# A change to a kernel

A Trainium2 kernel in raw Bass. Each change is traced through the code before it is run; then its result is given, and at the end why.

## The inputs

From the reference program:

~~~python
D_MODEL = 1024
BATCH = 1
SEQ = 256
DEPTH = 2
N_META = 16
Q_BLOCK = 128
ROPE_THETA = 500000.0
RMS_EPS = 1e-6
MLA_HEADS = 8
MLA_NOPE = 64
MLA_ROPE = 32
MLA_V = 64
MLA_Q_RANK = 384
MLA_KV_RANK = 256
DIFF_HEADS = 4
DIFF_DH = 64
DIFF_ROPE = DIFF_DH // 4
D_FF = -(-(8 * D_MODEL) // (3 * 256)) * 256
COL_Q_LAT = MLA_Q_RANK
COL_KV_LAT = MLA_KV_RANK
COL_K_ROPE = MLA_ROPE
COL_DIFF_Q = DIFF_HEADS * 2 * DIFF_DH
COL_DIFF_K = DIFF_HEADS * 2 * DIFF_DH
COL_DIFF_V = DIFF_HEADS * 2 * DIFF_DH
COL_GATE_A = D_MODEL
COL_GATE_B = D_MODEL
IN_COLS = COL_Q_LAT + COL_KV_LAT + COL_K_ROPE + COL_DIFF_Q + COL_DIFF_K + COL_DIFF_V + COL_GATE_A + COL_GATE_B
kernel_name = "hybrid_mla_diffattn_gated_block"
_drawn_inputs = setup_inputs
def setup_inputs(seed: int = 0) -> dict:
    key = jax.random.key(seed)
    ks = jax.random.split(key, 20)
    f32 = jnp.float32
    def w(k, shape, fan_in):
        return jax.random.normal(k, shape, f32) * (fan_in ** -0.5)
    def gain(k, shape):
        return 1.0 + 0.02 * jax.random.normal(k, shape, f32)
    return {
        "x": jax.random.normal(ks[0], (BATCH, SEQ, D_MODEL), f32),
        "meta_tokens": jax.random.normal(ks[1], (N_META, D_MODEL), f32),
        "norm_mix_pre": gain(ks[2], (DEPTH, D_MODEL)),
        "norm_mix_post": gain(ks[3], (DEPTH, D_MODEL)),
        "norm_ffn_pre": gain(ks[4], (DEPTH, D_MODEL)),
        "norm_ffn_post": gain(ks[5], (DEPTH, D_MODEL)),
        "w_in": w(ks[6], (DEPTH, D_MODEL, IN_COLS), D_MODEL),
        "mla_q_norm": gain(ks[7], (DEPTH, MLA_Q_RANK)),
        "mla_kv_norm": gain(ks[8], (DEPTH, MLA_KV_RANK)),
        "mla_w_uq": w(ks[9], (DEPTH, MLA_Q_RANK, MLA_HEADS * (MLA_NOPE + MLA_ROPE)), MLA_Q_RANK),
        "mla_w_ukv": w(ks[10], (DEPTH, MLA_KV_RANK, MLA_HEADS * (MLA_NOPE + MLA_V)), MLA_KV_RANK),
        "w_o_mla": w(ks[11], (DEPTH, MLA_HEADS * MLA_V, D_MODEL), MLA_HEADS * MLA_V),
        "diff_lambda": 0.1 * jax.random.normal(ks[12], (DEPTH, 4, DIFF_DH), f32),
        "diff_subln": gain(ks[13], (DEPTH, 2 * DIFF_DH)),
        "w_o_diff": w(ks[14], (DEPTH, DIFF_HEADS * 2 * DIFF_DH, D_MODEL), DIFF_HEADS * 2 * DIFF_DH),
        "w_out": w(ks[15], (DEPTH, D_MODEL, D_MODEL), D_MODEL),
        "w_gate_up": w(ks[16], (DEPTH, D_MODEL, 2 * D_FF), D_MODEL),
        "w_down": w(ks[17], (DEPTH, D_FF, D_MODEL), D_FF),
    }
def setup_inputs(seed=0):
    import zlib
    import numpy as np
    out = dict(_drawn_inputs(seed))
    spreads = {}
    factors = {'norm_ffn_post': 3.379,
     'mla_q_norm': 8.0,
     'mla_kv_norm': 7.302,
     'diff_lambda': 8.0,
     'diff_subln': 7.788}
    for name, (base, spread) in spreads.items():
        noise = np.random.default_rng([zlib.crc32(name.encode()), seed]).standard_normal(out[name].shape)
        drawn = base * np.exp(spread * noise) if base else spread * noise
        out[name] = __import__('jax').numpy.asarray(drawn.astype(out[name].dtype))
    for name, factor in factors.items():
        out[name] = (out[name] * factor).astype(out[name].dtype)
    return out
~~~

## The kernel

This version passes the check below. Parts that the changes do not touch are left out, as marked.

~~~python
import concourse.bass as bass
from concourse import mybir
from contextlib import ExitStack
import math
import numpy as np
P = 128
D_MODEL, SEQ, DEPTH, N_META = 1024, 256, 2, 16
TOK = SEQ + N_META
MLA_HEADS, NOPE, ROPE, MLA_V = 8, 64, 32, 64
Q_RANK, KV_RANK = 384, 256
DIFF_HEADS, DIFF_DH = 4, 64
DIFF_ROPE = DIFF_DH // 4
# ... lines 13 to 15 left out
DIFF_SCALE = 1.0 / math.sqrt(DIFF_DH)
LAM_INIT = [0.8 - 0.6 * math.exp(-0.3 * l) for l in range(DEPTH)]
MASKED = -1e30
# ... lines 19 to 31 left out
B0, B1, A0, A1 = 0, 272, 272, 416
# ... lines 33 to 36 left out
UNITS = DIFF_HEADS + MLA_HEADS
MAPS = 2 * DIFF_HEADS + MLA_HEADS
PRODUCTS = DIFF_HEADS + MLA_HEADS // 2
def first_map(u):
    return 2 * u if u < DIFF_HEADS else u + DIFF_HEADS
MOVED = range(DIFF_HEADS, UNITS - 2)
SENDS = 4
FETCHES = 2
def moved_to(l, u):
    return len(MOVED) * l + u - MOVED[0] + 1
def pair_moved_to(l, u):
    return len(MOVED) // 2 * l + (u - MOVED[0]) // 2 + 1
def turned_to(l, u):
    return (UNITS - len(MOVED)) * l + (u if u < MOVED[0] else u - len(MOVED)) + 1
# ... lines 51 to 58 left out
PE_ADDS = {POST_MIX, POST_FFN, NORMS + POST_MIX, NORMS + POST_FFN}
LAST_NORM = NORMS * DEPTH - 1
CHUNKS = {PRE_MIX: KC, NQ: QC, NKV: KVC, POST_MIX: KC, PRE_FFN: KC, POST_FFN: KC}
# ... lines 62 to 69 left out
G_MIXPRE, G_MIXPOST, G_FFNPRE, G_FFNPOST, G_Q, G_KV, G_SUB = 0, 8, 16, 24, 32, 35, 37
# ... lines 71 to 81 left out
class Plan:
    def __init__(self):
# ... lines 84 to 105 left out
        self.bank, self.before = [], []
        last = {}
# ... lines 108 to 120 left out
        for l in range(DEPTH):
            for k in range(NORMS):
                if k in CHUNKS and (l or k != PRE_MIX):
                    K = l * NORMS + k
                    self.sq0[K], self.add0[K] = s, a
                    for c in range(1, CHUNKS[k]):
                        last = c == CHUNKS[k] - 1 and K in PE_ADDS
# ... lines 128 to 130 left out
                        users.append(("sum", K) if last else ("add", a))
                    s += CHUNKS[k]
def build_trunk(nc: bass.Bass, xT, x_rows, first_weights, weights, lam_in, consts, gain_rows, out):
    f32, f32r, bf16 = mybir.dt.float32, mybir.dt.float32r, mybir.dt.bfloat16
    ALU, ACT, AX = mybir.AluOpType, mybir.ActivationFunctionType, mybir.AxisListType
    plan = Plan()
    ctx = ExitStack()
    with ctx:
# ... lines 139 to 146 left out
        (w_raw, w_hi, w_lo, x_sb, hh, hl, y, rstd_h, rstd_q, acc, sq, rc_d, rs_d, rc_q, rs_q,
         cst, identb, maskb, small, pm_room, tres), at = place(base, [
# ... lines 149 to 151 left out
            ("rstd_h", [P, TOK], f32), ("rstd_q", [P, TOK], f32), ("acc", [P, 2, TOK], f32), ("sq", [P, 2, TOK], f32),
            ("rcos_d", [P, TOK], f32), ("rsin_d", [P, TOK], f32), ("rcos_q", [P, TOK], f32),
            ("rsin_q", [P, TOK], f32),
            ("cst", [P, C_ALL - 512 + 128], f32), ("identb", [P, P], bf16), ("maskb", [P, P], bf16),
            ("small", [P, 80], f32), ("pm_room", [P, 2, TOK], f32),
            ("tres", [P, TOK], f32)])
        (head_rstd,), _ = place(base + 4 * ((RAW + 2 * RING) * SLOT + GAIN_COLS + 4 * KC * TOK + 6 * TOK), [("head_rstd", [P, DIFF_HEADS * TOK], f32)])
        (e_second,), _ = place(base + 4 * ((RAW + 2 * RING) * SLOT + GAIN_COLS + 4 * KC * TOK + 2 * TOK), [("e_second", [P, 2, A1], f32)])
        assert _ <= base + 4 * ((RAW + 2 * RING) * SLOT + GAIN_COLS + 4 * KC * TOK + 6 * TOK)
        key_rotary_slots = [plan.slot[l, "lat", 5] for l in range(DEPTH)]
        kr_low, kr_sum = pm_room[0:ROPE, 0, :], pm_room[64:96, 1, :]
        lat_tmp_at = at - 4 * 3 * TOK
# ... lines 164 to 169 stand in the diff
            ("v_tok", [P, 3, 1024], f32), ("gates", [P, 16, TOK], f32)])
        gates_last_at = at - 4 * TOK
        k_t = nc.alloc_sbuf_tensor_at("k_t", [P, MLA_HEADS, TOK], f32, offset=base + 4 * ((RAW + 2 * RING) * SLOT + GAIN_COLS + 3 * KC * TOK))
        lat_at = at
        (lat_hi, lat_lo), at = place(lat_at, [("lat_hi", [P, QC + KVC, TOK], f32r), ("lat_lo", [P, QC + KVC, TOK], f32r)])
        (e_t, pt, ptm), _ = place(lat_at, [("e_t", [P, 2, E_COLS], f32), ("pt", [P, 2, N_META + PT_COLS], f32), ("ptm", [P, UNITS, 16], f32)])
        assert _ <= at
        v_at = at
        (kv_t, dv_t), at = place(v_at, [("kv_t", [P, MLA_HEADS, TOK], f32), ("dv_t", [P, DIFF_HEADS, TOK], f32)])
        (am_hi, am_lo, od), _ = place(v_at, [("am_hi", [P, 4, TOK], f32r), ("am_lo", [P, 4, TOK], f32r),
                                             ("od", [P, DIFF_HEADS, TOK], f32)])
        assert _ <= at
        (b_t,), at = place(at, [("b_t", [P, 4, TOK], f32)])
        (pt_a,), _ = place(base + 4 * ((RAW + 2 * RING) * SLOT + GAIN_COLS + 4 * KC * TOK + 6 * TOK), [("pt_a", [P, 2, N_META + PT_COLS], f32)])
        (pt_b0,), _ = place(lat_at + 4 * (2 * E_COLS + 2 * (N_META + PT_COLS) + 16 * UNITS), [("pt_b0", [P, N_META + PT_COLS], f32)])
        assert _ <= lat_at + 4 * 10 * TOK
        (pt_b1,), _ = place(lat_tmp_at + 4 * TOK, [("pt_b1", [P, N_META + PT_COLS], f32)])
        moved = nc.dram_tensor("moved", (DEPTH * len(MOVED) * A1, P), f32).ap()
        (pm,), _ = place(lat_tmp_at, [("pm", [16, 3, 256], f32)])
        (maskmb,), _ = place(gates_last_at, [("maskmb", [16, 256], bf16)])
# ... lines 190 to 192 left out
        (w_first,), _ = place(att0, [("w_first", [P, FIRST * SLOT], f32)])
        (x_tok, x_sq), _ = place(att0 + 4 * 16 * TOK, [("x_tok", [P, 3, D_MODEL], f32), ("x_sq", [P, 3, D_MODEL], f32)])
        dqk_at = att0 + 4 * MLA_HEADS * TOK
        (od_hi, od_lo), _ = place(dqk_at, [("od_hi", [P, 4, TOK], f32r), ("od_lo", [P, 4, TOK], f32r)])
        (ff_hi, ff_lo, gbuf, ubuf, sbuf_, pbuf), _ = place(att0, [
            ("ff_hi", [P, FC, TOK], f32r), ("ff_lo", [P, FC, TOK], f32r), ("gbuf", [P, 2, TOK], f32),
            ("ubuf", [P, 2, TOK], f32), ("sbuf", [P, 2, TOK], f32), ("pbuf", [P, 2, TOK], f32)])
        (gain_bc, r_tok), _ = place(_, [("gain_bc", [P, D_MODEL], f32), ("r_tok", [P, 2, D_MODEL], f32)])
        assert _ <= nc.sbuf_usable_end
        (o_tok, o_sq), _ = place(base + 4 * ((RAW + 2 * RING) * SLOT + GAIN_COLS + KC * TOK), [("o_tok", [P, 2, D_MODEL], f32), ("o_sq", [P, 2, D_MODEL], f32)])
        assert _ <= base + 4 * ((RAW + 2 * RING) * SLOT + GAIN_COLS + 3 * KC * TOK)
# ... lines 204 to 216 left out
        mx = [small[:, 56 + 4 * i:60 + 4 * i] for i in range(2)]
        sm = [small[:, 64 + 4 * i:68 + 4 * i] for i in range(2)]
# ... lines 219 to 223 left out
        pscale, nscale = small[:, 32:35], small[:, 36:38]
# ... lines 225 to 231 left out
        ps = [ctx.enter_context(nc.psum_tensor(f"bank{i}", [P, 512], f32)) for i in range(8)]
        def sem(name):
            return ctx.enter_context(nc.semaphore(name))
        piece_in = [sem(f"piece_in{q}") for q in range(len(PIECES))]
        rows_in, row_squared = sem("rows_in"), sem("row_squared")
        piece_hi, piece_lo = sem("piece_hi"), sem("piece_lo")
        raw_in = [sem(f"raw_in{i}") for i in range(RAW)]
        x_in = [sem(f"x_in{q}") for q in range(5)]
        id_in, tables_in, mask_in, lam_loaded, out_done = (sem(n) for n in ("id_in", "tables_in", "mask_in", "lam_loaded", "out_done"))
        hi_ready, lo_ready = sem("hi_ready"), sem("lo_ready")
        pe_done, tile_free, act_free = sem("pe_done"), sem("tile_free"), sem("act_free")
        dve_step = sem("dve_step")
        warm_ready, const_ready, lam_ready, lam_exp = sem("warm_ready"), sem("const_ready"), sem("lam_ready"), sem("lam_exp")
        sq_ready, sq_added = sem("sq_ready"), sem("sq_added")
        norm_sum, norm_std, norm_rec, norm_bc, norm_ready = (sem(n) for n in ("norm_sum", "norm_std", "norm_rec", "norm_bc", "norm_ready"))
        r_ready, h_hi, h_lo = sem("r_ready"), sem("h_hi_ready"), sem("h_lo_ready")
        lat_ready_hi = sem("lat_hi_ready")
        rope_in, rope_done, kr_ready, kr_copied = sem("rope_in"), sem("rope_done"), sem("kr_ready"), sem("kr_copied")
        k_copied, q_placed = sem("k_copied"), sem("q_placed")
        v_ready, v_copied = sem("v_ready"), sem("v_copied")
        v_padded, probs_padded = sem("v_padded"), sem("probs_padded")
# ... lines 253 to 258 stand in the diff
        pt_ready, pt_copied, pv_ready, out_hi, out_copied = (sem(n) for n in ("pt_ready", "pt_copied", "pv_ready", "out_hi", "out_copied"))
        eps_ready = sem("eps_ready")
        od_summed = sem("od_summed")
        od_squared, od_ready, od_hi_ready, od_lo_ready = sem("od_squared"), sem("od_ready"), sem("od_hi_ready"), sem("od_lo_ready")
        sig_ready, mix_ready, mix_hi, mix_lo = sem("sig_ready"), sem("mix_ready"), sem("mix_hi"), sem("mix_lo")
        gain_rows_in, r_turned, r_tok_ready = sem("gain_rows_in"), sem("r_turned"), sem("r_tok_ready")
        r_sent = sem("r_sent")
        o_done, o_summed, o_biased, o_rooted, o_scaled, o_inverse, o_ready = (
            sem(n) for n in ("o_done", "o_summed", "o_biased", "o_rooted", "o_scaled", "o_inverse", "o_ready"))
        silu_done, ff_prod, ff_hi_ready, ff_lo_ready = sem("silu_done"), sem("ff_prod"), sem("ff_hi_ready"), sem("ff_lo_ready")
# ... lines 269 to 274 left out
        def bank_of(t):
            return plan.bank[t]
# ... lines 277 to 280 left out
            return DIFF_HEADS * (TOK - T0(l)) // 32
        def maps_of(u):
            if u < DIFF_HEADS:
                return [(4, e_t[:, u % 2, :], 0), (5, e_second[:, u % 2, :], 2)]
            return [(4 + u % 2, e_t[:, u % 2, :], 0)]
        def probs_of(u):
            if u not in MOVED:
                return pt[:, u % 2, :]
            return pt_a[:, u % 2, :] if (u - MOVED[0]) // 2 % 2 == 0 else (pt_b0, pt_b1)[u % 2][:, :]
        def moved_rows(l, u):
            return moved[(moved_to(l, u) - 1) * A1:moved_to(l, u) * A1, :]
        def T0(l):
            return 0 if l < DEPTH - 1 else N_META
        def boundary_from(b):
            return N_META if b >= 2 * DEPTH - 1 else 0
        @block.sync
        def _(sp):
# ... lines 298 to 303 left out
            for i, (a, b) in enumerate(PIECES):
# ... lines 305 to 322 left out
            for l in range(DEPTH):
                d0 = plan.slot[l, "down", 0]
                end = d0 if l < DEPTH - 1 else plan.slots
                def send_probs(u):
                    sp.wait_ge(probs_turned, moved_to(l, u))
# ... lines 328 to 330 left out
                def fetch_probs(u):
# ... lines 332 to 335 left out
                    if moved_to(l, u) > 1:
                        sp.wait_ge(probs_landed, 16 * FETCHES * (moved_to(l, u) - 1))
                    sp.wait_ge(probs_sent[u % 2], 16 * SENDS * pair_moved_to(l, u))
                    p, rows = probs_of(u), moved_rows(l, u)
                    sp.dma_start(p[:, N_META + T_B0:].rearrange("p (c q) -> p c q", c=2)[:, :, 0:P], rows[B0:B0 + 2 * P, :].rearrange("(c k) q -> k c q", c=2)).then_inc(probs_landed, 16)
                    sp.dma_start(p[:, N_META + T_A0:N_META + T_A0 + P], rows[A0:A0 + P, :]).then_inc(probs_landed, 16)
# ... lines 342 to 375 left out
        def _(act):
# ... lines 377 to 388 left out
            def square(K, c, src, t0):
# ... lines 390 to 393 left out
                else:
                    if plan.sq_free[K, c]:
                        how, value = plan.sq_free[K, c]
                        act.wait_ge(sq_added if how == "add" else norm_sum, value)
# ... lines 398 to 407 left out
            def latent_eps(K):
                act.wait_ge(norm_std, K + 1)
                act.activation(eps_h, std[K % 2][:, 0:len(CH)], ACT.Square, scale=math.sqrt(EPS)).then_inc(eps_ready, 1)
            def latent(l, i):
# ... lines 412 to 414 left out
                if l and i == 0:
                    act.wait_ge(pt_ready, turned_to(0, UNITS - 1))
                    act.wait_ge(probs_landed, 16 * FETCHES * moved_to(0, MOVED[-1]))
                square(K, i if i < QC else i - QC, ps[bank_of(t)][:, c0:TOK], c0)
                act.activation(lat_hi[:, i, c0:], ps[bank_of(t)][:, c0:TOK], ACT.Copy,
                               scale=gain[:, l, G_Q + i:G_Q + i + 1]).then_inc(lat_ready_hi, 1)
            def root(K, bank, width, t0, heads=1, col=0):
# ... lines 422 to 425 left out
                act.activation(std[K % 2][:, 0:n], ps[bank][:, col:col + n], ACT.Sqrt, bias=eps, scale=1.0 / width).then_inc(norm_std, 1)
            def boundary(b, K, g, l):
                t0 = boundary_from(b)
                for c in range(KC):
                    act.wait_ge(r_ready, KC * (b - 1) + c + 1)
                    act.activation(hh[:, c, t0:], r[:, c, t0:], ACT.Copy, scale=gain[:, l, g + c:g + c + 1]).then_inc(h_hi, 1)
# ... lines 432 to 437 left out
            def first_hi(*chunks):
                for c in chunks:
                    act.wait_ge(x_in[X_OF[c]], 16)
                    act.activation(hh[:, c, :], r[:, c, :], ACT.Copy, scale=gain[:, 0, G_MIXPRE + c:G_MIXPRE + c + 1]).then_inc(h_hi, 1)
# ... lines 442 to 467 left out
            for c in (1, 0):
                n = CH[c][1] - CH[c][0]
                act.activation(x_sq[0:n, c, :], x_tok[0:n, c, :], ACT.Square, accum_out=x_sum[0:n, c:c + 1]).then_inc(row_squared, 1)
            split(FIRST + 3)
            act.wait_ge(row_squared, len(CH))
            act.activation(std[0][:, 0:len(CH)], x_sum, ACT.Sqrt, bias=eps, scale=1.0 / D_MODEL).then_inc(norm_std, 1)
            latent_eps(PRE_MIX)
            latent(0, 4)
            for l in range(DEPTH):
# ... lines 477 to 495 left out
                act.activation(k_t[64:96, :, :], krope[64:96, None, :].to_broadcast([32, MLA_HEADS, TOK]), ACT.Copy).then_inc(kr_ready, 1)
# ... lines 497 to 510 left out
                def v_evac(g):
                    act.wait_ge(v_ready, 3 * l + g + 1)
                    if g == 0:
                        act.wait_ge(v_padded, l + 1)
                    for c, (a, b) in enumerate(KEYS):
                        n = b - a
                        if g == 0:
                            act.activation(v_tok[0:n, c, 0:512], ps[4 + c][0:n, :], ACT.Copy).then_inc(v_copied, 1)
# ... lines 519 to 532 stand in the diff
                        return
                    act.wait_ge(pv_ready, PRODUCTS * l + products_to(u))
                    if u < DIFF_HEADS:
                        act.activation(od[:, u, t0:], ps[7][:, t0:TOK], ACT.Copy).then_inc(out_copied, 1)
                        return
                    act.activation(am_hi[:, (u - DIFF_HEADS) // 2, t0:], ps[7][:, t0:TOK], ACT.Copy).then_inc(out_hi, 1)
                def fetch_edges(u):
                    if u == MOVED[0]:
                        act.wait_ge(edges_padded, l + 1)
                    if u >= MOVED[0] + 4:
                        act.wait_ge(pv_ready, PRODUCTS * l + products_to(u - 4))
                    if moved_to(l, u) > 1:
                        act.wait_ge(edges_landed, 16 * 2 * (moved_to(l, u) - 1))
                    act.wait_ge(probs_sent[u % 2], 16 * SENDS * pair_moved_to(l, u))
                    for at, row in ((T_A1, A0 + P), (T_B2, B0 + 2 * P)):
                        act.dma_start(probs_of(u)[0:16, N_META + at:N_META + at + 16], moved_rows(l, u)[row:row + 16, P - 16:]).then_inc(edges_landed, 16)
                def pt_evac(u):
                    if u in MOVED:
                        return
                    act.wait_ge(pt_ready, turned_to(l, u))
                    b = u % 2
                    act.activation(pt[:, b, N_META:], ps[6][:, 0:PT_COLS], ACT.Copy).then_inc(pt_copied, 1)
                for i in range(16):
                    u = i - 4
                    if u < 0:
                        split(S("gate") + i + HI_AHEAD)
                        if i < 3:
# ... lines 560 to 564 left out
                            if i == 1 and l == 0:
                                act.wait_ge(lam_ready, 1)
                                act.activation(lam_e, lamp, ACT.Exp).then_inc(lam_exp, 1)
                        elif l == 0:
                            act.wait_ge(meta_shift, 1)
                            act.activation(pm[:, 1, 0:128], pm[:, 0, 0:128], ACT.Exp, scale=pscale[0:16, 2:3])
                            act.activation(pm[:, 1, 128:256], pm[:, 0, 128:256], ACT.Exp, scale=DIFF_SCALE).then_inc(meta_exp, 1)
# ... lines 572 to 575 left out
                    if 2 <= u < DIFF_HEADS + 2:
                        hi_out(u - 2)
                    elif u - 4 in MOVED:
                        hi_out(u - 4)
                    split(S("gate") + i + HI_AHEAD)
                    if u - 2 in MOVED:
                        fetch_edges(u - 2)
                    if u == 0 and l == 0:
                        act.wait_ge(meta_pt, 1)
                        act.wait_ge(probs_padded, 1)
                        act.activation(ptm[0:16, :, :], ps[7][0:16, 256:256 + 16 * UNITS].rearrange("p (a b) -> p a b", a=UNITS), ACT.Copy).then_inc(meta_copied, 1)
                    if u == UNITS - 1:
                        act.activation(idle_act, eps, ACT.Sqrt)
                    if u == 5:
# ... lines 590 to 600 stand in the diff
                    emptied(act, TL("gate") + 4 * q + 3)
                    act.activation(gates[:, 4 * q:4 * q + 4, t0:], gates[:, 4 * q:4 * q + 4, t0:], ACT.Sigmoid).then_inc(sig_ready, 1)
                def heads_hi(a, b):
                    for d in range(a, b):
                        act.wait_ge(od_ready, DIFF_HEADS * l + d + 1)
                        act.activation(od_hi[:, d, t0:], od[:, d, t0:], ACT.Copy, scale=gsub[:, l:l + 1]).then_inc(od_hi_ready, 1)
# ... lines 607 to 686 left out
            for c in range(2):
                for n in range(2):
                    act.wait_ge(o_done, 2 * c + n + 1)
                    act.activation(o_sq[:, c, n * HALF:(n + 1) * HALF], ps[4 + 2 * c + n][:, :], ACT.Square,
                                   accum_out=o_sum[:, 2 * c + n:2 * c + n + 1]).then_inc(o_summed, 1)
                act.wait_ge(o_summed, 2 * c + 2)
                act.wait_ge(o_biased, c + 1)
                act.activation(o_std[:, c:c + 1], o_sum[:, 2 * c + 1:2 * c + 2], ACT.Sqrt, bias=o_bias[:, c:c + 1], scale=1.0 / D_MODEL).then_inc(o_rooted, 1)
        @block.gpsimd
        def _(pool):
            def sum_squares(K, t0):
                for c in range(1, CHUNKS[K % NORMS] - (K in PE_ADDS)):
# ... lines 699 to 701 left out
                    pool.tensor_tensor(acc[:, K % 2, t0:], acc[:, K % 2, t0:], sq[:, plan.sq_place[K, c], t0:], ALU.add).then_inc(sq_added, 1)
            def rope_add(l, i, dst, src):
# ... lines 704 to 708 left out
                pool.tensor_tensor(dst, dst, src, ALU.add).then_inc(rope_done, 1)
            def constants_cast():
# ... lines 711 to 713 left out
                pool.tensor_copy(identb[:, :], ident)
                pool.tensor_copy(maskb[:, :], stage[:, 0, 0:P])
                pool.tensor_copy(maskmb[:, 0:128], stage[0:16, 0, 128:256])
                pool.tensor_copy(maskmb[:, 128:256], stage[0:16, 1, 0:128]).then_inc(const_ready, 1)
            for l in range(DEPTH):
                t0, K0 = T0(l), NORMS * l
                sum_squares(K0 + NQ, t0)
                sum_squares(K0 + NKV, 0)
                if l == 0:
                    constants_cast()
# ... lines 724 to 729 stand in the diff
                pool.wait_ge(pe_done, plan.tile_done[plan.tile[l, "ukv", MLA_HEADS - 1]])
                rope_add(l, 2, dqk[:, 4:8, :], rot["dk"])
                rope_add(l, 3, q_rot[:, :, t0:], rot["uq"][:, :, t0:])
                pool.wait_ge(rope_done, 4 * (l + 1))
                if l == 0:
                    pool.memset(ptm[:, :, :], 0.0)
                pool.memset(e_t[:, :, A1:E_COLS], 0.0).then_inc(probs_padded, 1)
                if l == 0:
                    pool.wait_ge(meta_copied, 1)
                else:
                    emptied(pool, plan.tile[l, "ukv", MLA_HEADS - 1])
                for p in (probs_of(MOVED[0]), probs_of(MOVED[1]), pt_b0, pt_b1):
                    ins = pool.memset(p[:, N_META + T_A1:].rearrange("p (c q) -> p c q", q=16)[:, ::(T_B2 - T_A1) // 16, :], 0.0)
                ins.then_inc(edges_padded, 1)
                if l == 0:
                    for u in range(UNITS):
                        if u - (2 if u not in MOVED else 4) in (0, 1, 4, 5):
                            pool.wait_ge(pv_ready, products_to(u - (2 if u not in MOVED else 4)))
                        if u >= UNITS - 2:
                            pool.wait_ge(pv_ready, DIFF_HEADS)
                        pool.tensor_copy(probs_of(u)[:, 0:N_META], ptm[:, u, :]).then_inc(meta_placed, 1)
                pool.wait_ge(norm_bc, K0 + NDIFF + 1)
                for d in range(DIFF_HEADS):
                    w = TOK - t0
                    pool.tensor_tensor(od[:, d, t0:], head_rstd[:, d * w:(d + 1) * w], od[:, d, t0:], ALU.mult).then_inc(od_ready, 1)
                for m in range(KC):
                    emptied(pool, plan.tile[l, "ob", m])
                    pool.tensor_tensor(gates[:, 8 + m, t0:], gates[:, 8 + m, t0:], gates[:, m, t0:], ALU.add).then_inc(mix_ready, 1)
                sum_squares(K0 + POST_MIX, t0)
                sum_squares(K0 + PRE_FFN, t0)
                def product(j, i=None):
# ... lines 761 to 767 left out
                    pool.tensor_tensor(pbuf[:, j % 2, t0:], sbuf_[:, j % 2, t0:], ubuf[:, j % 2, t0:], ALU.mult).then_inc(ff_prod, 1)
# ... lines 769 to 777 left out
        def _(dve):
            steps = [0]
            def step(ins):
                steps[0] += 1
                ins.then_inc(dve_step, 1)
                return steps[0]
            def after(v):
                dve.wait_ge(dve_step, v)
# ... lines 786 to 802 left out
            def take(K, bank, dst, t0):
                dve.wait_ge(norm_bc, K + 1)
                dve.tensor_copy(dst[:, t0:], ps[bank][:, 64 + t0:64 + TOK]).then_inc(norm_ready, 1)
            def evac(t, dst, factor, rows=slice(0, P), t0=0):
                dve.wait_ge(pe_done, plan.tile_done[t])
                dve.tensor_tensor(dst, ps[bank_of(t)][rows, t0:TOK], factor, ALU.mult).then_inc(tile_free, 1)
            def lo_part(b, c, g, l, t0):
                dve.wait_ge(h_hi, KC * b + c + 1)
                dve.scalar_tensor_tensor(out=hl[:, c, t0:], in0=r[:, c, t0:], scalar=gain[:, l, g + c:g + c + 1],
                                         in1=hh[:, c, t0:].bitcast(f32), op0=ALU.mult, op1=ALU.subtract).then_inc(h_lo, 1)
            def residual(b, K, gp, lp, t0):
                parts, made = (tres, rstd_q), {}
                def product(c):
                    if c >= 2:
                        dve.wait_ge(r_ready, KC * (b - 1) + c - 1)
                    ins = dve.scalar_tensor_tensor(out=parts[c % 2][:, t0:], in0=y[:, c, t0:], scalar=gain[:, lp, gp + c:gp + c + 1],
# ... lines 819 to 823 left out
                def add(c):
# ... lines 825 to 828 left out
                    dve.tensor_tensor(r[:, c, t0:], r[:, c, t0:], parts[c % 2][:, t0:], ALU.add).then_inc(r_ready, 1)
# ... lines 830 to 844 left out
            dve.memset(identb[:, :], 0.0).then_inc(warm_ready, 1)
            def piece_split(i):
# ... lines 847 to 851 left out
                ins = dve.tensor_tensor(w_lo[:, 0:FIRST, a * P:b * P], piece_of(w_first, a, b), w_hi[:, 0:FIRST, a * P:b * P].bitcast(f32), ALU.subtract)
# ... lines 853 to 864 left out
            def latent_lo(l, i):
# ... lines 866 to 868 left out
                dve.scalar_tensor_tensor(out=lat_lo[:, i, c0:], in0=ps[bank_of(t)][:, c0:TOK], scalar=gain[:, l, G_Q + i:G_Q + i + 1],
                                         in1=lat_hi[:, i, c0:].bitcast(f32), op0=ALU.mult, op1=ALU.subtract).then_inc(tile_free, 1)
# ... lines 871 to 874 left out
            dve.reduce_sum(x_sum[:, 2:3], x_sq[:, 2, :], AX.X).then_inc(row_squared, 1)
# ... lines 876 to 880 left out
            def lambda_sums():
# ... lines 882 to 886 left out
                dve.reduce_sum(lamp, prod, AX.X).then_inc(lam_ready, 1)
# ... lines 888 to 896 left out
            for l in range(DEPTH):
# ... lines 898 to 922 left out
                dve.tensor_tensor(kr_sum, ps[bank_of(t)][0:ROPE, 0:TOK], kr_low, ALU.add).then_inc(tile_free, 1)
# ... lines 924 to 928 left out
                def query_scales(K, n):
# ... lines 930 to 936 left out
                    dve.tensor_scalar(nscale, pscale[:, 0:2], -1.0, None, ALU.mult).then_inc(norm_ready, 1)
                for st, base_c in (("dq", 0), ("dk", 4)):
# ... lines 939 to 959 left out
                    after(v)
# ... lines 961 to 963 left out
                for st, i in TURNS:
                    if st != "ukv":
                        split(S(st, i) + AHEAD)
                    if st == "dv":
                        evac(TL("dv", i), dv_t[:, i, :], rstd_h[:, :])
                        if i == 0:
                            after(products)
                            emptied(dve, TL("uq", 1))
                            dve.stream_shuffle(rot["uq"][:, :, t0:], rot["uq"][:, :, t0:], swap_m).then_inc(rope_in, 1)
                    elif st == "ukv":
# ... lines 974 to 977 left out
                    elif i == 0:
                        for j in range(2):
                            t = TL("uq", j)
                            dve.wait_ge(pe_done, plan.tile_done[t])
                            products = step(dve.tensor_tensor(rot["uq"][:, j, t0:], ps[bank_of(t)][:, t0:TOK], sin_m[:, t0:], ALU.mult))
                            evac(t, q_rot[:, j, t0:], cos_m[:, t0:], t0=t0)
                def gate(i):
# ... lines 985 to 1001 stand in the diff
                    e = maps_of(u)[0][1]
                    dve.wait_ge(exp_ready, M + 1)
                    v = step(dve.reciprocal(s[:, 0:2], s[:, 0:2]))
                    after(v)
                    v = step(dve.tensor_scalar(e[:, B0:B1], e[:, B0:B1], s[:, 0:1], None, ALU.mult))
                    ins = dve.tensor_scalar(e[:, A0:A1], e[:, A0:A1], s[:, 1:2], None, ALU.mult)
                    if u >= DIFF_HEADS:
                        ins.then_inc(probs_ready, 1)
                        if u in MOVED:
                            after(v)
                            dve.wait_ge(probs_ready, UNITS * l + u + 1)
                            if u - 2 in MOVED:
                                dve.wait_ge(probs_sent[u % 2], 16 * SENDS * pair_moved_to(l, u - 2))
                            dve.transpose(e_second[:, u % 2, :], e[:, 0:A1]).then_inc(probs_turned, 1)
                        return
                    step(ins)
                    dve.wait_ge(exp_ready, M + 2)
                    v = step(dve.reciprocal(s[:, 2:4], s[:, 2:4]))
                    after(v)
                    v = step(dve.tensor_scalar(s[:, 2:4], s[:, 2:4], neglam[:, l:l + 1], None, ALU.mult))
                    after(v)
                    for part, (a, b), done in ((1, (A0, A1), probs_first), (0, (B0, B1), probs_ready)):
                        dve.scalar_tensor_tensor(out=e[:, a:b], in0=e_second[:, u % 2, a:b], scalar=s[:, 2 + part:3 + part],
                                                 in1=e[:, a:b], op0=ALU.mult, op1=ALU.add).then_inc(done, 1)
# ... lines 1026 to 1031 left out
                for i in range(16):
                    u = i - 4
                    if u < 0:
# ... lines 1035 to 1039 left out
                        if i == 3 and l == 0:
# ... lines 1041 to 1055 left out
                            dve.tensor_tensor(pm[:, 2, 128:192], pm[:, 2, 128:192], pm[:, 2, 192:256], ALU.add).then_inc(meta_probs, 1)
# ... lines 1057 to 1067 left out
                    if u == 6:
                        n = head_blocks(l)
                        dve.wait_ge(od_squared, l + 1)
                        dve.tensor_reduce(head_part[:, 0:n], od_sq[:, 0:32 * n].rearrange("p (b j) -> p b j", j=32), AX.X, ALU.add, apply_transpose=True).then_inc(od_summed, 1)
# ... lines 1072 to 1077 left out
                dve.transpose(head_rstd[:, 0:32 * n].rearrange("p (b j) -> p b j", j=32), head_rec[:, 0:n, None].to_broadcast([P, n, 32])).then_inc(norm_bc, 1)
# ... lines 1079 to 1081 left out
                for m in range(KC):
# ... lines 1083 to 1085 left out
                    if m in (4, 5):
                        for d in (2 * m - 8, 2 * m - 7):
                            dve.wait_ge(od_hi_ready, DIFF_HEADS * l + d + 1)
                            dve.scalar_tensor_tensor(out=od_lo[:, d, t0:], in0=od[:, d, t0:], scalar=gsub[:, l:l + 1],
                                                     in1=od_hi[:, d, t0:].bitcast(f32), op0=ALU.mult, op1=ALU.subtract).then_inc(od_lo_ready, 1)
# ... lines 1091 to 1122 left out
                def pair(j, i=None, first=False):
# ... lines 1124 to 1129 left out
                    for k, buf in ((0, gbuf), (1, ubuf)):
# ... lines 1131 to 1133 left out
                        dve.tensor_tensor(buf[:, j % 2, t0:], ps[bank_of(t + k + (0 if i is None else RING))][:, t0:TOK], rstd_h[:, t0:], ALU.mult).then_inc(tile_free, 1)
# ... lines 1135 to 1167 left out
            for c in range(2):
                halves = [slice(n * HALF, (n + 1) * HALF) for n in range(2)]
                for n, cols in enumerate(halves):
                    dve.wait_ge(o_summed, 2 * c + n + 1)
                    if n == 0:
                        dve.tensor_scalar(o_bias[:, c:c + 1], o_sum[:, 2 * c:2 * c + 1], 1.0 / D_MODEL, EPS, ALU.mult, ALU.add).then_inc(o_biased, 1)
                    dve.tensor_tensor(o_tok[:, c, cols], ps[4 + 2 * c + n][:, :], gain_bc[:, cols], ALU.mult).then_inc(o_scaled, 1)
# ... lines 1175 to 1178 left out
                for cols in halves:
                    dve.scalar_tensor_tensor(out=o_tok[:, c, cols], in0=o_tok[:, c, cols], scalar=o_rec[:, c:c + 1], in1=r_tok[:, c, cols],
                                             op0=ALU.mult, op1=ALU.add).then_inc(o_ready, 1)
        @block.tensor
        def _(pe):
# ... lines 1184 to 1262 left out
            def sums(a, bank, col, srcs, count=True, last_ready=None):
                chunks = token_chunks(a)
                for s, src in enumerate(srcs):
                    if s:
                        last_ready()
                    for c, (t_a, _) in enumerate(chunks):
                        last = s == len(srcs) - 1 and c == len(chunks) - 1
# ... lines 1270 to 1272 left out
            def norm_sums(K, bank, t0):
# ... lines 1274 to 1279 left out
                sums(t0, bank, 0, parts, last_ready=lambda: pe.wait_ge(sq_ready, plan.sq0[K] + CHUNKS[k]))
# ... lines 1281 to 1298 left out
            for l in range(DEPTH):
# ... lines 1300 to 1368 left out
                def meta_rows():
                    pe.matmul(ps[7][0:16, 0:256], identb[0:16, 0:16], maskmb[:, :], start=True, stop=False)
                    maps = [(q, k) for u_ in range(4, 12) for q, k in qk(u_, 0, 16)]
                    maps += [qk(u_, 0, 16)[s] for s in range(2) for u_ in range(4)]
                    for m, (q, k) in enumerate(maps):
# ... lines 1374 to 1378 left out
                def meta_transposes():
                    pe.wait_ge(meta_probs, 1)
                    for u in range(UNITS):
                        m = 8 + u if u < DIFF_HEADS else u - DIFF_HEADS
                        mm = pe.matmul(ps[7][0:16, 256 + 16 * u:272 + 16 * u], pm[:, 2, 16 * m:16 * m + 16], ident[0:16, 0:16],
                                       start=True, stop=True)
                    mm.then_inc(meta_pt, 1)
# ... lines 1386 to 1400 stand in the diff
                    pe.matmul(ps[6][:, HEAD_SUMS:HEAD_SUMS + n], same_place, head_part[:, 0:n], start=True, stop=True).then_inc(norm_sum, 1)
                def first_scores():
                    pe.wait_ge(v_copied, 9 * (l + 1))
                    scores(0)
                def transposes(u):
                    if u < DIFF_HEADS:
                        pe.wait_ge(probs_first, DIFF_HEADS * l + u + 1)
                    else:
                        pe.wait_ge(probs_ready, UNITS * l + u + 1)
                    if u == 0:
                        pe.wait_ge(probs_padded, l + 1)
                    else:
                        pe.wait_ge(pt_copied, turned_to(l, u) - 1)
                    e = maps_of(u)[0][1]
                    for end, src in ((T_A1 + 16, A0 + P), (T_A0 + P, A0), (T_B2 + 16, B0 + 2 * P), (T_B0 + P, B0), (T_B1 + P, B0 + P)):
                        if u < DIFF_HEADS and end == T_B2 + 16:
                            pe.wait_ge(probs_ready, UNITS * l + u + 1)
                        mm = pe.transpose(ps[6][:, end - P:end], e[:, src:src + P], ident)
                    mm.then_inc(pt_ready, 1)
                def pv(u):
                    if u in MOVED:
                        pe.wait_ge(probs_landed, 16 * FETCHES * moved_to(l, u))
                        pe.wait_ge(edges_landed, 16 * 2 * moved_to(l, u))
                    else:
                        pe.wait_ge(pt_copied, turned_to(l, u))
# ... lines 1426 to 1547 left out
            def part(k, c, n):
# ... lines 1549 to 1609 left out
        S = lambda name, i=0: plan.slot[l, name, i]
# ... lines 1611 to 1643 left out
def kernel(x, meta_tokens, norm_mix_pre, norm_mix_post, norm_ffn_pre, norm_ffn_post, w_in, mla_q_norm,
# ... lines 1645 to 1667 left out
    ins = [nc.dram_tensor(k, v.shape, f32, kind="ExternalInput").ap() for k, v in arrays.items()]
# ... lines 1669 to 1672 left out
~~~

## The check

Each version is built for the chip and then run in the instruction-level simulator with its race detector on. The run must end, and the outputs must be finite and agree with the reference within bounds. A version can fail by a data race, a semaphore race, a deadlock, NaN or inf, wrong values, a read of memory that it has not written, or a refusal by the build. The simulator fills memory that was never written with NaN and refuses most reads of bytes that still belong to an earlier tile. The race detector takes semaphore waits and drains, with what follows from them, as order. Queue order serves between TensorE's matmuls and transposes, except in the row-tile case below; on another engine it does not order a compute instruction's write after an earlier compute instruction's read, whatever the distance. It also counts as data races, when nothing orders them, two engines on one PSUM bank and 32-partition quadrant, reads included; two matmuls from different row tiles of one tiling mode into one bank and quadrant; and two Pool instructions in which different Q7 cores both read or both write the same 16 partitions, the cores being counted from each operand's start partition. A wait on an engine's compute instruction covers its earlier compute instructions. Most reads of SBUF or PSUM bytes last written under another tensor's name are refused, padding included.

## Change 1, to the kernel above

~~~diff
--- before.py
+++ after.py
@@ -164,6 +164,7 @@
         r = x_sb[:, GAIN_COLS:].rearrange("p (k t) -> p k t", k=KC)
         gain = x_sb[:, 0:DEPTH * GAINS].rearrange("p (l g) -> p l g", l=DEPTH)
         rstd_kv = tres
+        mask = rstd_q
         att0 = at
         (q_t, dqk, v_tok, gates), at = place(att0, [
             ("q_t", [P, MLA_HEADS, TOK], f32), ("dqk_t", [P, 8, TOK], f32),
@@ -253,6 +254,7 @@
         meta_half, meta_scores, meta_shift, meta_exp = (sem(n) for n in ("meta_half", "meta_scores", "meta_shift", "meta_exp"))
         meta_probs, meta_pt, meta_copied, meta_placed = sem("meta_probs"), sem("meta_pt"), sem("meta_copied"), sem("meta_placed")
         probs_first = sem("probs_first")
+        mask_ready = sem("mask_ready")
         probs_turned, probs_landed, edges_landed, edges_padded = (sem(n) for n in ("probs_turned", "probs_landed", "edges_landed", "edges_padded"))
         probs_sent = [sem(f"probs_sent{i}") for i in range(2)]
         scores_ready, negmax_ready, exp_ready, probs_ready = (sem(n) for n in ("scores_ready", "negmax_ready", "exp_ready", "probs_ready"))
@@ -519,14 +521,11 @@
                         else:
                             act.activation(v_tok[0:n, c, 512 + 256 * (g - 1):768 + 256 * (g - 1)], ps[4 + c][0:n, 0:256], ACT.Copy).then_inc(v_copied, 1)
                 def exps(u):
-                    if u - 2 in MOVED:
-                        act.wait_ge(probs_turned, moved_to(l, u - 2))
-                    for m, (bank, e, s) in enumerate(maps_of(u)):
+                    for m, (_, e, s) in enumerate(maps_of(u)):
                         act.wait_ge(negmax_ready, MAPS * l + first_map(u) + m + 1)
                         for part, (a, b) in enumerate(((B0, B1), (A0, A1))):
-                            scale = DIFF_SCALE if u < DIFF_HEADS else pscale[:, part:part + 1]
-                            last = act.activation(e[:, a:b], ps[bank][:, a:b], ACT.Exp, bias=mx[u % 2][:, s + part:s + part + 1],
-                                                  scale=scale, accum_out=sm[u % 2][:, s + part:s + part + 1])
+                            last = act.activation(e[:, a:b], e[:, a:b], ACT.Exp, bias=mx[u % 2][:, s + part:s + part + 1],
+                                                  scale=-1.0, accum_out=sm[u % 2][:, s + part:s + part + 1])
                         last.then_inc(exp_ready, 1)
                 def hi_out(u):
                     if not ends_product(u):
@@ -590,11 +589,11 @@
                         act.wait_ge(out_copied, PRODUCTS * l + DIFF_HEADS)
                         w = TOK - t0
                         act.activation(od_sq[:, 0:DIFF_HEADS * w].rearrange("p (a b) -> p a b", a=DIFF_HEADS), od[:, :, t0:], ACT.Square).then_inc(od_squared, 1)
-                hi_out(MOVED[-1])
                 pt_evac(UNITS - 1)
                 act.wait_ge(norm_sum, K0 + NDIFF)
                 n = head_blocks(l)
                 act.activation(head_std[:, 0:n], ps[6][:, HEAD_SUMS:HEAD_SUMS + n], ACT.Sqrt, bias=eps, scale=1.0 / (2 * DIFF_DH)).then_inc(norm_std, 1)
+                hi_out(MOVED[-1])
                 split(S("oa") + HI_AHEAD)
                 hi_out(UNITS - 1)
                 def sigmoids(q):
@@ -724,6 +723,8 @@
                     pool.wait_ge(const_ready, 2)
                 rope_add(l, 0, krope[64:96, :], b_t[64:96, 0, :])
                 pool.wait_ge(rope_done, 4 * l + 1)
+                pool.memset(mask[:, 0:TOK - P], 0.0)
+                pool.tensor_copy(mask[:, TOK - P:], maskb[:, :]).then_inc(mask_ready, 1)
                 pool.memset(v_tok[:, 2, :], 0.0).then_inc(v_padded, 1)
                 pool.wait_ge(v_padded, l + 1)
                 rope_add(l, 1, dqk[:, 0:4, t0:], rot["dq"][:, :, t0:])
@@ -985,17 +986,19 @@
                     evac(TL("gate") + i, gates[:, i, t0:], rstd_h[:, t0:], t0=t0)
                 def negmax(u):
                     U = UNITS * l + u
-                    if U >= 2:
-                        dve.wait_ge(probs_ready, U - 1)
-                    for m, (bank, _, s) in enumerate(maps_of(u)):
+                    if u - 2 in MOVED:
+                        dve.wait_ge(probs_turned, moved_to(l, u - 2))
+                    elif U >= 2:
+                        dve.wait_ge(pt_ready, turned_to(l, u - 2) if u >= 2 else turned_to(l - 1, u - 2 + UNITS))
+                    if u == 0:
+                        dve.wait_ge(mask_ready, l + 1)
+                    for m, (bank, e, s) in enumerate(maps_of(u)):
                         dve.wait_ge(scores_ready, MAPS * l + first_map(u) + m + 1)
-                        dve.reduce_max(mx[u % 2][:, s:s + 1], ps[bank][:, B0:B1], AX.X)
-                        v = step(dve.reduce_max(mx[u % 2][:, s + 1:s + 2], ps[bank][:, A0:A1], AX.X))
-                        after(v)
-                        if u < DIFF_HEADS:
-                            dve.tensor_scalar(mx[u % 2][:, s:s + 2], mx[u % 2][:, s:s + 2], -DIFF_SCALE, None, ALU.mult).then_inc(negmax_ready, 1)
-                        else:
-                            dve.tensor_tensor(mx[u % 2][:, s:s + 2], mx[u % 2][:, s:s + 2], nscale, ALU.mult).then_inc(negmax_ready, 1)
+                        for part, (a, b) in enumerate(((B0, B1), (A0, A1))):
+                            last = dve.tensor_tensor_reduce(out=e[:, a:b], in0=ps[bank][:, a:b], in1=mask[:, TOK - b + a:],
+                                                            scale=-DIFF_SCALE if u < DIFF_HEADS else nscale[:, part:part + 1], scalar=-MASKED,
+                                                            op0=ALU.add, op1=ALU.min, accum_out=mx[u % 2][:, s + part:s + part + 1])
+                        last.then_inc(negmax_ready, 1)
                 def probs(u):
                     M = MAPS * l + first_map(u)
                     s = sm[u % 2]
@@ -1386,15 +1389,12 @@
                 def scores(u):
                     U = UNITS * l + u
                     if U:
-                        pe.wait_ge(exp_ready, MAPS * l + first_map(u))
+                        pe.wait_ge(negmax_ready, MAPS * l + first_map(u))
                     banks = (ps[4], ps[5]) if u < DIFF_HEADS else (ps[4 + u % 2],)
                     for bank, (q_b, k) in zip(banks, qk(u, 144, 272)):
                         pe.matmul(bank[:, B0:B1], q_b, k, start=True, stop=False)
                     for bank, (q_a, k) in zip(banks, qk(u, 16, 144)):
-                        pe.matmul(bank[:, A0:A1], q_a, k[:, 0:144], start=False, stop=False)
-                    for bank in banks:
-                        diagonals = bank[:, 144:432].rearrange("p (a b) -> p a b", a=2)[:, :, 0:P]
-                        pe.matmul(diagonals, identb[:, :], maskb[:, None, :].to_broadcast([P, 2, P]), start=False, stop=True).then_inc(scores_ready, 1)
+                        pe.matmul(bank[:, A0:A1], q_a, k[:, 0:144], start=False, stop=True).then_inc(scores_ready, 1)
                 def head_sums():
                     n = head_blocks(l)
                     pe.wait_ge(od_summed, l + 1)
~~~

### Trace

1. Hunks in order.
 - `mask = rstd_q`: a new name for the [P, 272] f32 tile `rstd_q`.
 - `mask_ready`: a new semaphore.
 - `exps`: the `probs_turned` wait goes. Exp now reads and writes `e` in place, with scale -1.0 and bias `mx`.
 - ACT tail: `hi_out(MOVED[-1])`, unit 9, moves behind `pt_evac(11)`, the `norm_sum` wait and the `head_std` root.
 - Pool: two writes to `mask` after `rope_done >= 4*l+1`.
 - `negmax`: waits change, and two `tensor_tensor_reduce` per map write `e` and `mx`.
 - `scores`: waits on `negmax_ready` instead of `exp_ready`. The diagonal matmul goes, and the A matmul carries `stop` and `scores_ready`.

2. Mask geometry. The removed matmul added `maskb` at bank columns 144:272 and 288:416. For part B, a=0 and b=272, so the slice is `mask[:, 0:]`, 272 wide, with `maskb` landing at 144:272. For part A, a=272 and b=416, so the slice is `mask[:, 128:]`, 144 wide: 16 zeros, then `maskb` at 288:416. Shapes and places match in both parts.

3. Arithmetic. `out` is -scale*(score+mask) and `mx` is its minimum, started at `-MASKED` = 1e30. Exp(-out + mx) is exp(scale*score - max). For MLA, `nscale` is `pscale` times -1, one column per part, as the old ACT scale used. A masked Diff element becomes about 1.25e29, and its exponential is 0. The same row sum is accumulated, so the values agree.

4. Operands. There is one PSUM input and one SBUF input, so the limit of one PSUM tensor input, which the Trainium skill states for VectorE, is kept. The output is fp32 in SBUF. For MLA the `scale` is a [P, 1] f32 pointer, for Diff a number, and `scalar` is an fp32 immediate. The Trainium skill describes both kinds of scalar but not this builder's signature. All start on partition 0. No printed rule refuses it, though the pointer scale remains a build risk.

5. Who writes `mask` before its first read? Pool writes columns 0:144 and 144:272, all 272, under the tensor `rstd_q`. `mask_ready` reaches l+1, and `negmax(0)` waits for `l + 1`. `maskb` is cast before `const_ready`, which Pool has waited to 2. Both writes precede the signal, and the Pool operands share partitions core by core.

6. Is another value in `rstd_q` lost? Printed users are `parts = (tres, rstd_q)` in `residual`. Layer 1's Pool write follows `rope_done >= 5`, whose rope inputs come from DVE after layer 0's residual, so those reads are earlier. The residual after attention overwrites `mask` on DVE, once its mask reads have gone through `negmax_ready`, ACT and `exp_ready` back to DVE. MLA queries take their norm through `pscale`, and the printed `q_rot` evacuation uses `cos_m`. The lines filling `pscale`, `cos_m` and any `take` into `rstd_q` are left out, so a late reader there is neither shown nor excluded.

7. Does DVE now overwrite `e_t` too early? MOVED is 4..9. For u=2, `turned_to(0,0)` is 1, so `pt_ready >= 1` means PE has read unit 0's `e`. For u=5 the wait is `turned_to(l,3)`. For u=6 it is `probs_turned >= moved_to(l,4)`, DVE's own transpose completed. For u=11 it is unit 9's transpose. For layer 1, u=0 and 1 wait `turned_to(0,10)` = 5 and `turned_to(0,11)` = 6. Each count names the right reader.

8. `mx[u%2]` was read by `exps(u-2)`. `pt_ready` or `probs_turned` for u-2 follows `probs(u-2)`, which waited `exp_ready`. That also stands in for the removed `probs_ready` and ACT `probs_turned` waits.

9. First write of `e_t[:, 0]` in a layer lies on `lat_hi` bytes. DVE waits `scores_ready`, and the latent matmuls precede the scores on PE. `e_second` lies over `acc` and `sq`, whose norm readers precede `norm_bc`, which DVE waited for. It starts two TOK rows after `rstd_h`, just past `rstd_q`, so it does not touch `mask`.

10. DVE writes `e_second` at layer 1, u=0, while sends of units 8 and 9 are DMA reads of it. DVE's direct `probs_sent` wait ends at unit 7. However, SP waits `probs_sent` before its fetch, `pv` waits `probs_landed`, and layer 1's input passes through those products to DVE. The order is transitive.

11. Banks 4 and 5. `scores(u)` waits `MAPS*l+first_map(u)` negmaxes, so every earlier PSUM read is over. ACT no longer reads score PSUM. DVE may read bank 4 while PE finishes bank 5; those are different banks. B's `start=True` clears bits before A writes other columns with start=False, and A overwrites. Both matmuls of one bank use the same map's operands.

12. Can `negmax` on `pt_ready(u-2)` close a cycle? Its transposes need `probs(u-2)`, which was already required before `negmax(u)`. Formerly ACT also had to be behind that transpose before overwriting `e`. DVE now blocks one stage earlier, so a gate evacuation behind it could matter. The PE loop and DVE loop order are left out.

13. Moved `hi_out(9)`. Now `out_hi` for product (8,9) follows `pt_ready(11)` and `norm_sum`. A cycle needs a PE wait for that copy, such as one in `pv(11)`, to stand before `transposes(11)` or `head_sums`, or a DVE wait on `out_hi` to stand before `probs(11)`. `head_sums` waits only `od_summed`, raised at DVE's u==6, and writes bank 6 with no `pt_copied` wait. It can therefore stand before the last transposes or behind `pv(11)`, which waits `pt_copied`. The tail order is left out; the printed lines show no cycle, but this one is not closed.

14. Weighing. Values, mask shape, buffer reuse and PSUM order hold on the printed lines. The riskiest new access is DVE writing `e` before Exp, closed by `dve.wait_ge(pt_ready, ...)` and `dve.wait_ge(probs_turned, ...)`. A pass is forecast, with the ACT tail deadlock the chief residual risk and a build refusal of the pointer scale next.

Verdict before the run: it passes the check (chance of passing: 66 in 100).

### Result

The version failed with a data race.

~~~text
RaceCondition: Single-core race (core 0)
WRITE(head_rstd_70) without proper synchronization with prior op READ(pt_a_88) which is PE instruction #1129, but this WRITE is only synchronized with PE instructions through #1116.
Prior Instruction I-5775 :  PE Matmult wait:S[meta_placed]>=10 out=[dt.float32@bank7_set:[[512, 64], [1, 272]]] in=[dt.float32@pt_a_88_set:[[864, 128], [1, 272]], dt.float32@v_tok_74_set+768:[[3072, 128], [1, 64]]] start_tensor_calc=True stop_tensor_calc=False tile_size=(128, 64) tile_position=(0, 0) 
Current Instruction I-3096 : DVE StreamTranspose wait:S[norm_rec]>=4 out=[dt.float32@head_rstd_70_set:[[1088, 128], [1, 1088]]] in=[dt.float32@pm_room_68_set+128:[[544, 128], [1, 34], [0, 32]]]  update:S[norm_bc]++1
~~~

## Trying a fix

DVE's transpose into `head_rstd` is ordered only after PE #1116, while PE #1129 reads `pt_a`. Both tiles start at the same offset, so the write lands on probabilities in use. `pt_a` serves units 4, 5, 8 and 9. Column 768 of `v_tok` is MLA head 4, so the reader is unit 8's product with unit 9. Formerly `hi_out(MOVED[-1])` waited for that product's `pv_ready` before ACT's root, and `norm_std` likely passed that order to DVE's reciprocal through the left-out lines. The move behind the root removed it; `norm_sum` proves only what PE issued up to `head_sums`. With `pt_a` still serving units 8 and 9 at these bytes, the repair must order the transpose after product 7 of the layer. A wait at the overwrite supplies this and keeps the move. No other printed write shows this loss.

~~~diff
--- before.py
+++ after.py
@@ -1079,4 +1079,5 @@
                 dve.reciprocal(head_rec[:, 0:n], head_std[:, 0:n]).then_inc(norm_rec, 1)
                 dve.wait_ge(norm_rec, K + 1)
+                dve.wait_ge(pv_ready, PRODUCTS * l + products_to(MOVED[-1]))
                 dve.transpose(head_rstd[:, 0:32 * n].rearrange("p (b j) -> p b j", j=32), head_rec[:, 0:n, None].to_broadcast([P, n, 32])).then_inc(norm_bc, 1)
                 out_part(MOVED[-1])
~~~

The count is 7 in layer 0 and 15 in layer 1, the one `hi_out(9)` uses, so both readers of `pt_a` finish before the overwrite, and Pool inherits the order through `norm_bc`. The later `pv_ready` increment follows the counted ones on PE. The old ACT wait already put this transpose behind that product, so no new cycle is expected. Remaining risks are layer 1's use of `rstd_q` and left-out lines that relied on the moved copy. Chance of passing: 80 in 100.

The patched version passed the check.

The run confirms that `pv_ready` before the transpose removes the reported race and opens no deadlock in either layer; the patched version was not run on a chip. The patch cures the fault and keeps the whole change. Putting `hi_out(MOVED[-1])` back before the Sqrt should also serve, at the cost of the move; that was not run. The path through DVE's reciprocal and the definition of `products_to` remain readings of left-out lines.

## Why change 1 failed

The deciding rule is the check's: a write needs order, from semaphore waits or drains and what follows from them, after another engine's read of the same bytes. Before the change, `hi_out(MOVED[-1])` stood ahead of the Sqrt that raises `norm_std`, and its wait protected the overwrite. On a chip it is a real hazard too: the Trainium skill's architecture page calls unsynchronised access by independent engines to the same memory hazardous, and PE could multiply reciprocal norms as probabilities.

The trace in hindsight. Step 13 missed the fault. It asked only whether the later copy could close a deadlock, and never what the copy's `act.wait_ge(pv_ready, PRODUCTS * l + products_to(u))` protected downstream of the Sqrt. The printed placements of `head_rstd` and `pt_a`, and `probs_of`, which gives units 8 and 9 `pt_a`, were enough to raise the question. No other printed wait puts that product before the root, since `head_sums` waits only `od_summed` and `pt_evac(UNITS - 1)` only `pt_ready`.

The PE loop order is left out, so the trace could not tell that the instructions behind both signals come before that product.

Step 14 then said that buffer reuse holds on the printed lines, which is false for `head_rstd` over `pt_a`. It named DVE's writes of `e` as the riskiest access and never weighed `head_rstd`. The deadlock left open in step 13 does not exist in the patched version, which keeps the moved line and ran to its end.

To carry over. When a line holding a wait is moved behind an instruction that signals another engine, list what that wait ordered for the signal's receivers, including writes to tensors placed on the same bytes under another name.
